# A change to a kernel

A Trainium2 kernel in Tile. Each change is traced through the code before it is run; then its result is given, and at the end why.

## The inputs

From the reference program:

~~~python
D_MODEL = 1024
BATCH = 1
SEQ = 256
DEPTH = 2
GRID_W = 64
CTX_LEN = 256
EPS = 1e-6
ROPE_THETA = 10000.0
Q_BLOCK = 128
LRU_WIDTH = 512
LRU_BLOCKS = 8
LRU_BLOCK = LRU_WIDTH // LRU_BLOCKS
CONV_W = 4
LRU_C = 8.0
MLA_HEADS = 8
MLA_Q_RANK = 256
MLA_KV_RANK = 128
MLA_NOPE = 64
MLA_ROPE = 32
MLA_V = 64
MLA_SCALE = (MLA_NOPE + MLA_ROPE) ** -0.5
GQA_HEADS = 8
GQA_KV_HEADS = 2
GQA_GROUP = GQA_HEADS // GQA_KV_HEADS
GQA_DIM = 64
GQA_SCALE = GQA_DIM ** -0.5
N_BRANCH = 3
BRANCH_W = 512
N_GROUPS = 4
EXPERTS_PER_GROUP = 8
N_EXPERTS = N_GROUPS * EXPERTS_PER_GROUP
TOP_K = 2
D_EXPERT = 256
KV_SIZES = (LRU_WIDTH, MLA_KV_RANK, MLA_ROPE, GQA_KV_HEADS * GQA_DIM, GQA_KV_HEADS * GQA_DIM)
Q_SIZES = (LRU_WIDTH, MLA_Q_RANK, GQA_HEADS * GQA_DIM, N_BRANCH * D_MODEL)
KV_SIDE = LRU_WIDTH + MLA_KV_RANK + MLA_ROPE + 2 * GQA_KV_HEADS * GQA_DIM
D_IN = KV_SIDE + LRU_WIDTH + MLA_Q_RANK + GQA_HEADS * GQA_DIM + N_BRANCH * D_MODEL
~~~

The reference program's inputs, by name, type and shape:

~~~text
x: float32 [1, 256, 1024]
c: float32 [1, 1024]
ctx: float32 [1, 256, 1024]
c_ctx: float32 [1024]
w_mod: float32 [2, 1024, 6144]
b_mod: float32 [2, 6144]
g_mix: float32 [2, 1024]
g_ffn: float32 [2, 1024]
w_in: float32 [2, 1024, 5280]
conv_w: float32 [2, 4, 512]
conv_b: float32 [2, 512]
lru_wa: float32 [2, 2, 8, 64, 64]
lru_ba: float32 [2, 2, 512]
lru_wi: float32 [2, 2, 8, 64, 64]
lru_bi: float32 [2, 2, 512]
lru_lambda: float32 [2, 2, 512]
mla_gq: float32 [2, 256]
mla_wuq: float32 [2, 256, 768]
mla_gkv: float32 [2, 128]
mla_wukv: float32 [2, 128, 1024]
gqa_gq: float32 [2, 64]
gqa_gk: float32 [2, 64]
w_branch: float32 [2, 3, 512, 1024]
w_out: float32 [2, 1024, 1024]
moe_wg: float32 [2, 1024, 4]
moe_bg: float32 [2, 4]
moe_we: float32 [2, 1024, 32]
moe_be: float32 [2, 32]
moe_w1: float32 [2, 32, 1024, 256]
moe_w3: float32 [2, 32, 1024, 256]
moe_w2: float32 [2, 32, 256, 1024]
g_final: float32 [1024]
~~~

## The kernel

This version passes the check below. Parts that the changes do not touch are left out, as marked.

~~~python
import math
import numpy as np
import concourse.bass as bass
import concourse.tile as tile
from concourse import mybir
F32 = mybir.dt.float32
F32R = mybir.dt.float32r
BF16 = mybir.dt.bfloat16
I32 = mybir.dt.int32
AF = mybir.ActivationFunctionType
ALU = mybir.AluOpType
AX = mybir.AxisListType.X
PSUM = bass.MemoryType.PSUM
D, SEQ, CTX, DEPTH = 1024, 256, 256, 2
EPS = 1e-6
CAP = 64
NE = 32
W_BLOCKS = [(0, 256), (256, 256), (512, 160), (672, 256), (928, 256), (1184, 256),
            (1440, 256), (1696, 256), (1952, 256)] + [(2208 + 256 * i, 256) for i in range(12)]
W_OFF = {}
_o = 0
for _c, _n in W_BLOCKS:
    W_OFF[_c] = (_o, _n)
    _o += 8 * _n
CI, CPM, CPG, CON, COH, CTR, CRT, CIO, CSL = 0, 128, 256, 384, 416, 448, 576, 1600, 1856
NC = 1872 + 32
SGM, SGF, SCW, SCB, SBA, SBI, SLM, SGQ, SGKV, SHQ, SHK, SBM, SBR, SWR = (
    0, 8, 16, 32, 36, 44, 52, 60, 62, 63, 64, 65, 113, 114)
NS = 114 + 8 * 36
class Net:
    def __init__(self, tc, ap, dbg=None):
        self.tc, self.nc, self.ap, self.dbg = tc, tc.nc, ap, dbg or {}
        self.fallback, self.nw, self.na = True, 3, (19, 20)
        self.wcnt = self.nx = 0
        self.nb1 = 16
    def ps(self, tag, shape=(128, 512), dt=F32, name=None):
        return self.pp.tile(list(shape), dt, tag=tag, name=name or "ps_" + tag)
    def tiny(self, shape, dt=F32, name="ty"):
        return self.ty.tile(list(shape), dt, name=name)
    def tiny1(self, shape, dt=F32, name="ty"):
        return self.ty1.tile(list(shape), dt, name=name)
    def dump(self, name, ap):
        if name in self.dbg:
            self.nc.sync.dma_start(self.dbg[name], ap)
    def mark(self, name, ins):
        if hasattr(self, "marks"):
            self.marks.append((name, ins.ins.name))
    def dumpi(self, name, i, ap):
        if name in self.dbg:
            self.nc.sync.dma_start(self.dbg[name][:, i, :], ap)
    def wblock(self, src, shape):
        n = self.wcnt % (self.nw + self.nx)
        self.wcnt += 1
        if n < self.nw:
            t = self.wp.tile([128, 2048], F32, tag="w", name="wblk")
        else:
            t = self.mo.tile([128, 2048], F32, tag="wx", name="wblk", bufs=self.nx)
        n = int(np.prod(shape))
        v = t[:, :n]
        if len(shape) == 2:
            v = v.rearrange("p (a b) -> p a b", b=shape[1])
        elif len(shape) == 3:
            v = v.rearrange("p (a b c) -> p a b c", b=shape[1], c=shape[2])
        if src is not None:
            self.nc.sync.dma_start(v, src)
        return v
    def win(self, l, c):
        off, n = W_OFF[c]
        return self.wblock(self.ap["w_in"][l, :, off:off + 8 * n].rearrange("p (k c) -> p k c", c=n), (8, n))
    def rsqrt(self, out, ms, shape):
        v = self.nc.vector
        y, t = out, self.tiny(shape, name="nt")
        v.tensor_scalar(y.bitcast(I32), ms.bitcast(I32), -0.5, 1597463007.0, op0=ALU.mult, op1=ALU.add)
        for _ in range(3):
            v.tensor_tensor(t, y, y, op=ALU.mult)
            v.scalar_tensor_tensor(t, t, -0.5, ms, op0=ALU.mult, op1=ALU.mult)
            v.scalar_tensor_tensor(y, t, 1.5, y, op0=ALU.add, op1=ALU.mult)
    def bcast_rows(self, ps, cols):
        for t, c in enumerate(cols):
            self.nc.tensor.transpose(ps[:, 128 * t:128 * t + 128], c, self.ident)
    def stat(self, p, j, off, T):
        sq = self.sqp.tile([128, 512], F32, tag="sq", name="sq")
        self.nc.scalar.activation(sq[:, :T], self.xT[:, j, off:off + T], AF.Square)
        q = j % 4
        self.nc.tensor.matmul(p[32 * q:32 * q + 32, :T], self.ones32, sq[:, :T], start=j < 4, stop=j >= 4)
    def rows(self):
        return self.sqp.tile([128, 512], F32, tag="rows", name="rows")
    def rstd(self, p, T, rows=None):
        nc, TT = self.nc, T // 128
        if rows is None:
            rows = self.rows()
            nc.vector.tensor_copy(rows[:, :T], p[:, :T])
        pc = self.ps("t", (128, 4, 128))
        for t in range(TT):
            nc.tensor.transpose(pc[:, t, :], rows[:, 128 * t:128 * t + 128], self.ident)
        ss = self.tiny([128, TT], name="ss")
        nc.vector.reduce_sum(ss, pc[:, :TT, :].rearrange("p t (c r) -> p t c r", r=32)[:, :, :, 0], axis=AX)
        ms = self.tiny([128, TT], name="ms")
        nc.vector.tensor_scalar(ms, ss, 1.0 / D, EPS, op0=ALU.mult, op1=ALU.add)
        r = self.tiny([128, TT], name="rs")
        self.rsqrt(r, ms, [128, TT])
        return r
    def rstd_b(self, r, T):
        pb = self.ps("m")
        self.bcast_rows(pb, [r[:, t:t + 1].to_broadcast([128, 128]) for t in range(T // 128)])
        return pb
    def norm(self, pb, off, T, G, SH, j, out):
        nc = self.nc
        for s in range(T // 256):
            r = 1 - s if T == 512 else 0
            c = slice(256 * s, 256 * s + 256)
            nc.vector.scalar_tensor_tensor(out[:, c], self.xT[:, j, off:off + T][:, c], G[:, j, r:r + 1], pb[:, c],
                                           op0=ALU.mult, op1=ALU.mult)
            nc.scalar.activation(out[:, c], out[:, c], AF.Identity, bias=SH[:, j, r:r + 1])
    def norm_split(self, pb, G, SH, j, hi, lo):
        nc = self.nc
        t = self.sqp.tile([128, 512], F32, tag="sq", name="hf")
        for s in range(2):
            c, sh = slice(256 * s, 256 * s + 256), SH[:, j, 1 - s:2 - s]
            nc.vector.scalar_tensor_tensor(t[:, c], self.xT[:, j, c], G[:, j, 1 - s:2 - s], pb[:, c],
                                           op0=ALU.mult, op1=ALU.mult)
            if j % 2:
                nc.scalar.activation(hi[:, c], t[:, c], AF.Identity, bias=sh)
                nc.vector.scalar_tensor_tensor(lo[:, c], t[:, c], sh, hi[:, c].bitcast(F32),
                                               op0=ALU.add, op1=ALU.subtract)
            else:
                nc.scalar.activation(t[:, c], t[:, c], AF.Identity, bias=sh)
        if j % 2 == 0:
            self.split(t, hi, lo, nc.gpsimd)
    def split(self, src, hi, lo, eng=None):
        self.nc.scalar.activation(hi, src, AF.Copy)
        if eng is None:
            self.nc.vector.tensor_tensor(lo, src, hi.bitcast(F32), op=ALU.subtract)
        else:
            self.gtt(lo, src, hi.bitcast(F32), ALU.subtract)
    def gtt(self, out, a, b, op):
        self.nc.gpsimd.tensor_tensor(out, a, b, op=op)
    def gcopy(self, out, a):
        self.nc.gpsimd.tensor_scalar(out, a, 1.0, None, op0=ALU.mult)
    def wsplit(self, w, c0, nk, m=128, eng=None):
        parts = []
        for k0 in range(0, nk, 4):
            t = self.mx.tile([128, 2, 4, 128], F32R, tag="sp", name="spl")
            hi, lo = t[:, 0, :, :m], t[:, 1, :, :m]
            self.split(w[:, k0:k0 + 4, c0:c0 + m], hi, lo, eng)
            parts += [(hi[:, k], lo[:, k]) for k in range(4)]
        return parts
    def dense(self, p, w, x, cs, first=True, last=True, mark=None):
        nk = len(x)
        for k in range(nk):
            (hi, lo), (xh, xl) = w[k], x[k]
            i = self.nc.tensor.matmul(p, hi, xh[:, cs], start=first and k == 0, stop=False)
            if k == 0 and mark:
                self.mark(mark, i)
            self.nc.tensor.matmul(p, hi, xl[:, cs], start=False, stop=False)
            self.nc.tensor.matmul(p, lo, xh[:, cs], start=False, stop=last and k == nk - 1)
    def gr(self, tag, name, dt=F32, shape=(128, 512)):
        return self.mx.tile(list(shape), dt, tag=tag, name=name)
    def gl(self, tag, name, dt=F32):
        return self.mx.tile([128, self.Tq], dt, tag="b" if tag == "a" and self.Tq == 256 else tag, name=name)
    def mod_steps(self, l, b):
        st = {}
        def step(k):
            if k == 0:
                st["p"] = self.ps("d")
            p = st["p"]
            w = self.wblock(self.ap["w_mod"][l, 128 * k:128 * k + 128, 2048 * b:2048 * b + 2048], (2048,))
            for c in range(4):
                self.nc.tensor.matmul(p[32 * c:32 * c + 32, :], self.csil[:, k, :], w[:, 512 * c:512 * c + 512],
                                      start=k == 0, stop=k == 7)
            if k == 7:
                self.mod_end(l, b, p)
        return [lambda k=k: step(k) for k in range(8)]
    def mod_first(self, l):
        nc, st = self.nc, {}
        def step(h, k2):
# ... lines 177 to 207 left out
            m = self.sqp.tile([128, 512], F32, tag="rows", name="mrow")
# ... lines 209 to 221 left out
    def mod_end(self, l, b, p):
        nc = self.nc
        m = self.sqp.tile([128, 512], F32, tag="rows", name="mrow")
        nc.vector.tensor_copy(m, p)
        pt = self.ps("t", (128, 4, 128))
# ... lines 227 to 229 left out
        src = pt.rearrange("p j (c q) -> p c j q", q=32)
# ... lines 231 to 256 left out
    def gain(self, sc, g):
        for r in range(2):
            self.nc.vector.scalar_tensor_tensor(sc[:, :, r], sc[:, :, r], 1.0, g, op0=ALU.add, op1=ALU.mult)
    def proj(self, tag, w, c0, m, cs, hT, mark=None, xs=None):
        p = self.ps(tag)
        self.dense(p[:m, cs], self.wsplit(w, c0, 8, m), hT, xs or cs, mark=mark)
        return p
    def mixer(self, l, pb):
# ... lines 265 to 270 left out
        L, A, Z = slice(lo, 512), slice(0, 512), slice(0, Tq)
# ... lines 272 to 282 left out
        def xsplit(kh, i):
            return self.wsplit(w[i // 2][:, 4 * kh:4 * kh + 4], 128 * (i % 2), 4)
# ... lines 285 to 291 left out
        def domods(n):
            for _ in range(min(n, len(mods))):
                mods.pop(0)()
        bd = []
        for i in range(4):
            t = self.mx.tile([128, 4, 128], F32, tag="z" if full else "a", name="bd")
# ... lines 298 to 319 left out
        wuq = self.mx.tile([128, 2, 768], F32, tag="wuq", name="wuq")
        nc.sync.dma_start(wuq, ap["mla_wuq"][l].rearrange("(k p) c -> p k c", p=128))
        wukv = self.mx.tile([128, 1024], F32, tag="wukv", name="wukv")
# ... lines 323 to 325 left out
        def lru(i2):
            A_, G_ = {}, {}
            T = self.gr("lt", "lt", F32, (128, 4, 512))
# ... lines 329 to 362 left out
        def sq_of(p, cs):
            q = self.sqp.tile([128, 512], F32, tag="sq", name="sqn")
            s.activation(q[:, cs], p[:, cs], AF.Square)
            return q
        def tok_major(rows, parts):
            pc = self.ps("t", (128, 4, 128))
            for t in range(4):
                n = parts(t)
                if n:
                    nc.tensor.transpose(pc[:, t, :n], rows[:n, 128 * t:128 * t + 128], self.ident[:n, :n])
            return pc
        def rope_in(x, n, perm, cs, sn, eng):
            pr = self.ps("m")
            nc.tensor.matmul(pr[:n, :256], perm[:n, :n], x[:n], start=True, stop=True)
            a = self.sqp.tile([128, 512], F32, tag="sq", name="ra")
            v.tensor_tensor(a[:n, :256], pr[:n, :256], sn[:n], op=ALU.mult)
            if eng is v:
                v.tensor_tensor(x[:n], x[:n], cs[:n], op=ALU.mult)
            else:
                self.gtt(x[:n], x[:n], cs[:n], ALU.mult)
            v.tensor_tensor(x[:n], x[:n], a[:n, :256], op=ALU.add)
# ... lines 384 to 390 left out
        rows = self.sqp.tile([128, 512], F32, tag="rows", name="rows")
# ... lines 392 to 408 left out
        ms = self.tiny([128, 4, 2], name="mms")
# ... lines 410 to 414 left out
        pb = self.ps("m")
        self.bcast_rows(pb, [mrs[:, t, 0:1].to_broadcast([128, 128]) for t in range(4)])
        v.tensor_tensor(ckv, ckv, pb, op=ALU.mult)
# ... lines 418 to 420 left out
        def gates(i2):
            w = self.win(l, 928 + 256 * i2)
            for i in (2 * i2, 2 * i2 + 1):
                p = self.proj("acc", w, 128 * (i % 2), 128, L, hT)
                a, x = self.gl("z", "ga"), self.gl("gt", "gx")
                s.activation(x, p[:, L], AF.Copy)
                s.activation(a, p[:, L], AF.Square, scale=0.044715 ** 0.5)
                v.scalar_tensor_tensor(a, a, 1.0, x, op0=ALU.add, op1=ALU.mult)
                s.activation(a, a, AF.Tanh, scale=0.7978845608028654)
                v.scalar_tensor_tensor(a, a, 1.0, x, op0=ALU.add, op1=ALU.mult)
                gel.append(a)
# ... lines 432 to 468 left out
        def softmax(pS, n, rs):
            nb = self.tiny([128, 1], name="nb")
            v.reduce_max(nb, pS[:, :n], axis=AX, negate=True)
            v.tensor_tensor(nb, nb, rs, op=ALU.mult)
            P = self.gr("a", "P")
            sm_ = self.tiny([128, 1], name="sm")
            s.activation(P[:, :n], pS[:, :n], AF.Exp, bias=nb, scale=rs, accum_out=sm_)
            r = self.tiny([128, 1], name="r")
            v.reciprocal(r, sm_)
            v.tensor_scalar(P[:, :n], P[:, :n], r, None, op0=ALU.mult)
            return P
        def attend(qk, vcols, po, rs):
            for st in range(t0 // 2, 2):
# ... lines 482 to 491 left out
                for c2 in range(nk // 256):
                    PT = []
# ... lines 494 to 508 left out
        def y_split(ys):
            out = []
            for i in range(4):
                hi, lw = self.gl("y", "yh", F32R), self.gl("y", "yl", F32R)
                self.split(ys[:, i], hi, lw)
                out.append((hi, lw))
            return out
        steps = [(0, j) for j in range(8)]
        def fill(y, n):
            for _ in range(n):
                b, j = steps.pop(0)
                merge(b, j, y)
                domods(-(-len(mods) // (24 - 8 * b - j)))
# ... lines 522 to 528 left out
        for i in range(4):
# ... lines 530 to 536 left out
            V = self.gr("a", "V", F32, (128, 4, 128))
# ... lines 538 to 542 left out
            QT = [self.gl("a", "QT") for _ in range(2)]
            KT = KTs[i % 2]
# ... lines 545 to 568 left out
        rows = self.sqp.tile([128, 512], F32, tag="rows", name="rows")
        v.tensor_copy(rows[:32, :], pa[:32, :])
        pc = tok_major(rows, lambda t: 32)
        ms = self.tiny([128, 4, 2], name="kms")
# ... lines 573 to 577 left out
        gvT = self.gr("a", "gvT")
        s.activation(gvT, p, AF.Copy)
        pb = self.ps("m")
        for t in range(4):
            for hh in range(2):
                nc.tensor.matmul(pb[64 * hh:64 * hh + 64, 128 * t:128 * t + 128],
                                 krs[:, t, hh:hh + 1].to_broadcast([128, 64]), self.ident, start=True, stop=True)
        v.tensor_tensor(gk, gk, pb, op=ALU.mult)
        kh, kl = [[self.gr("a", "gk" + n, F32R) for _ in range(2)] for n in "hl"]
        for kv in range(2):
            r, o = slice(64 * kv, 64 * kv + 64), slice(64 - 64 * kv, 128 - 64 * kv)
            self.split(gk[r], kh[kv][r], kl[kv][r])
            s.activation(kh[kv][o], gk[r], AF.Copy)
            self.gcopy(kl[kv][o], kl[kv][r].bitcast(F32))
        gq = []
        pa = self.ps("m")
        for i in range(4):
# ... lines 595 to 599 left out
            s.activation(x, p[:, L], AF.Identity, scale=self.gqs[l][:, 2:3])
            nc.tensor.matmul(pa[32 * i:32 * i + 32, L], self.onesh, q[:, L], start=True, stop=True)
            gq.append(x)
        rows = self.sqp.tile([128, 512], F32, tag="rows", name="rows")
        v.tensor_copy(rows[:, L], pa[:, L])
        pc = tok_major(rows, lambda t: 128 if t >= t0 else 0)
        ms = self.tiny([128, 4, 8], name="qms")
        v.tensor_scalar(ms[:, t0:].rearrange("p t (c r) -> p t c r", r=2),
                        pc[:, t0:, :].rearrange("p t (c r) -> p t c r", r=32)[:, :, :, 0:2],
                        1.0 / 64, EPS, op0=ALU.mult, op1=ALU.add)
        qrs = self.tiny([128, 4, 8], name="qrs")
        self.rsqrt(qrs[:, t0:], ms[:, t0:], [128, 4 - t0, 8])
        pv_ = self.ps("t", (128, 4, 128))
        for t in range(4):
            nc.tensor.transpose(pv_[:, t, :], gvT[:, 128 * t:128 * t + 128], self.ident)
        gv = self.gr("a", "gv", F32, (128, 4, 128))
        s.activation(gv, pv_, AF.Copy)
        for i in range(4):
            rope_in(gq[i][:, Tq - 256:], 128, self.permG, self.cosG, self.sinG, g)
        steps += [(1, j) for j in range(8)]
        y2 = self.gr("lt", "y2", F32, (128, 4, Tq))
        for i in range(4):
            po = self.ps("o")
            kv = i // 2
            qk = []
            for hh in range(2):
                q = self.gl("a", "qs", F32R)
                r, o = slice(64 * hh, 64 * hh + 64), slice(64 - 64 * hh, 128 - 64 * hh)
                self.split(gq[i][r], q[r], q[o])
                qk.append([(q, kh[kv]), (q[r], kl[kv][r])])
            attend(qk, lambda c, hh: gv[:, c, 64 * kv:64 * kv + 64], po, lambda t, hh: qrs[:, t, 2 * i + hh:2 * i + hh + 1])
            v.tensor_copy(y2[:, i], po[:, L])
            fill(y1, 2)
        y2 = y_split(y2)
        steps += [(2, j) for j in range(8)]
        fill(y2, 8)
        domods(99)
        T2 = 512 if l == 0 else 256
        x2 = 512 - T2
        pst, prt = self.ps("m"), self.ps("o")
        def tail(j):
            self.stat(pst, j, x2, T2)
            for r in range(T2 // 256):
                nc.tensor.matmul(prt[:36, 256 * r:256 * r + 256], self.wrg[l][:, 1 - r if T2 == 512 else 0, j, :],
                                 self.xT[:, j, x2 + 256 * r:x2 + 256 * r + 256], start=j + r == 0, stop=j == 7,
                                 skip_group_check=True)
        for j in range(8):
            if j % 2 == 0:
                w = self.wblock(ap["w_out"][l, :, 2048 * (j // 2):2048 * (j // 2) + 2048]
                                .rearrange("p (k c) -> p k c", c=256), (8, 256))
            p = self.proj("acc", w, 128 * (j % 2), 128, L, zs, f"wo{j}", Z)
            self.residual(j, p, lo, Tq, lo, M[:, 16:24, :])
            if j:
                tail(j - 1)
        tail(7)
        return pst, prt
    def residual(self, j, p, plo, T, xlo, G):
        for s in range(T // 256):
            x = self.xT[:, j, xlo + 256 * s:xlo + 256 * s + 256]
            r = 1 if xlo + 256 * s < 256 else 0
            self.nc.vector.scalar_tensor_tensor(x, p[:, plo + 256 * s:plo + 256 * s + 256], G[:, j, r:r + 1], x,
                                                op0=ALU.mult, op1=ALU.add)
    def route(self, l, p, rs, T):
        nc = self.nc
        v, s, g = nc.vector, nc.scalar, nc.gpsimd
        TT = T // 128
        lt = self.sqp.tile([128, 512], F32, tag="rows", name="lgT")
        s.activation(lt[:36, :T], p[:36, :T], AF.Copy)
        pt = self.ps("t", (128, 4, 128))
        for t in range(TT):
            nc.tensor.transpose(pt[:, t, :36], lt[:36, 128 * t:128 * t + 128], self.ident[:36, :36])
        Lg = self.tiny1([128, TT, 36], name="Lg")
        for t in range(TT):
            r = (1 if t < 2 else 0) if T == 512 else 0
            v.scalar_tensor_tensor(Lg[:, t, :], pt[:, t, :36], rs[:, t:t + 1], self.rrow[l][:, r, :],
                                   op0=ALU.mult, op1=ALU.add)
        gl, el = Lg[:, :, 0:4], Lg[:, :, 4:36]
        def b(x, n):
            return x[:, :, None].to_broadcast([128, TT, n])
        def io(n):
            return self.iota[:, None, :n].to_broadcast([128, TT, n])
        def first(eq, n, nm):
            cand = self.tiny1([128, TT, n], name=nm + "c")
            v.scalar_tensor_tensor(cand, eq, -64.0, io(n), op0=ALU.mult, op1=ALU.add)
            i = self.tiny1([128, TT], name=nm + "i")
            v.tensor_reduce(i, cand, axis=AX, op=ALU.min)
            oh = self.tiny1([128, TT, n], name=nm + "o")
            v.tensor_tensor(oh, cand, b(i, n), op=ALU.is_equal)
            return i, oh
# ... lines 689 to 702 left out
        v.tensor_tensor(tmp, el.rearrange("p t (g e) -> p t g e", e=8), goh[:, :, :, None].to_broadcast([128, TT, 4, 8]),
                        op=ALU.mult)
        es = self.tiny1([128, TT, 8], name="es")
        v.reduce_sum(es, tmp.rearrange("p t g e -> p t e g"), axis=AX)
        m1 = self.tiny1([128, TT], name="m1")
        v.reduce_max(m1, es, axis=AX)
        d1 = self.tiny1([128, TT, 8], name="d1")
        v.tensor_tensor(d1, es, b(m1, 8), op=ALU.subtract)
        eq1 = self.tiny1([128, TT, 8], name="eq1")
        v.tensor_scalar(eq1, d1, 0.0, None, op0=ALU.is_ge)
# ... lines 713 to 718 left out
        i2, _ = first(eq2, 8, "b")
        kp = self.mo.tile([128, 4, TT], F32, tag="kp", name="kp")
# ... lines 721 to 727 left out
        ek = self.mo.tile([128, 2, TT], F32, tag="ek", name="ek")
        for k, i in enumerate((i1, i2)):
            v.scalar_tensor_tensor(ek[:, k, :], gi, 8.0, i, op0=ALU.mult, op1=ALU.add)
        v.tensor_scalar(ek, ek, 576.0, None, op0=ALU.add)
# ... lines 732 to 742 left out
        rk = self.mo.tile([128, 2, TT], F32, tag="rk", name="rk")
# ... lines 744 to 749 left out
        mci = self.mo.tile([128, 1], I32, tag="mci", name="mci")
        v.tensor_scalar(mci, mc, -0.498, None, op0=ALU.add)
        return kp, ek, rk, mci
    def keys(self, kp, ek, rk, T):
        nc, TT = self.nc, T // 128
        v = nc.vector
        a = self.tiny([128, 2, TT], name="ka")
        v.tensor_scalar(a, rk, 0.0, -1e6, op0=ALU.is_lt, op1=ALU.mult)
# ... lines 758 to 762 left out
        kr = self.mo.tile([128, 4, T], F32, tag="krow", name="krow")
        for i in range(4):
            p = self.ps("t")
            self.bcast_rows(p, [kp[:, i, t:t + 1].to_broadcast([128, 128]) for t in range(TT)])
            nc.scalar.activation(kr[:, i, :T], p[:, :T], AF.Copy)
        return kr
    def experts(self, l, T, xlo, hh, kp, krow):
        nc = self.nc
        v, s, g = nc.vector, nc.scalar, nc.gpsimd
        TT = T // 128
        GF = self.modT[l][:, 40:48, :]
        ap = self.ap
        XG, W, H, CB, OB = {}, {}, {}, {}, {}
        def load(P):
            def blk(n, e, k):
                return self.wblock(ap[n][l, e].rearrange("(p k) f -> p k f", k=k), (k, 2048 // k))
            es = (2 * P, 2 * P + 1)
            W[P] = [[blk(n, e, k) for e in es] for n, k in (("moe_w1", 8), ("moe_w3", 8), ("moe_w2", 2))]
        def gather(q):
            kq = self.tiny([128, 2, TT], name="kq")
            v.tensor_scalar(kq, kp[:, 0:2, :], float(-256 * q), None, op0=ALU.add)
            G = self.mo.tile([128, TT, 256], F32R, tag="G", name="G", bufs=1)
            for t in range(TT):
                v.tensor_scalar(G[:, t, :], self.iota, kq[:, 0, t:t + 1], None, op0=ALU.is_equal)
                v.scalar_tensor_tensor(G[:, t, :], self.iota, kq[:, 1, t:t + 1], G[:, t, :].bitcast(F32),
                                       op0=ALU.is_equal, op1=ALU.add)
            xg = self.mo.tile([128, 8, 256], F32, tag="xg", name="xg", bufs=2)
            for j2 in range(4):
                p = self.ps("acc", (128, 2, 256))
                for jj in range(2):
                    j = 2 * j2 + jj
                    n = 0
                    for part in range(2):
                        for t in range(TT):
                            nc.tensor.matmul(p[:, jj, :], hh[part][:, t, j, :], G[:, t, :],
                                             start=n == 0, stop=n == 2 * TT - 1)
                            n += 1
                s.activation(xg[:, 2 * j2:2 * j2 + 2, :], p, AF.Copy)
            XG[q] = xg
        def combiner(P):
            sid = self.sid[:, P:P + 1]
            Cp = self.mo.tile([128, T], F32R, tag="C", name="C", bufs=4)
            v.tensor_scalar(Cp[:, :T], krow[:, 0, :T], sid, None, op0=ALU.is_equal)
            v.scalar_tensor_tensor(Cp[:, :T], krow[:, 1, :T], sid, Cp[:, :T].bitcast(F32),
                                   op0=ALU.is_equal, op1=ALU.add)
            pw = self.tiny([128, 2], name="pw")
            for k in range(2):
                junk = self.sqp.tile([128, 512], F32, tag="sq", name="junk")
                v.scalar_tensor_tensor(junk[:, :T], krow[:, k, :T], sid, krow[:, 2 + k, :T],
                                       op0=ALU.is_equal, op1=ALU.mult, accum_out=pw[:, k:k + 1])
            pw1 = self.tiny([128, 1], name="pw1")
            v.tensor_scalar(pw1, pw[:, 0:1], pw[:, 1:2], 0.5, op0=ALU.add, op1=ALU.mult)
            CB[P] = Cp, pw1
        def up(P):
            combiner(P)
            xg, ws = XG[P // 2], W[P]
            ph = self.ps("s", (128, 2, 256))
            for w3 in range(2):
                for k in range(8):
                    for i in range(2):
                        c0 = 128 * (P % 2) + 64 * i
                        ii = nc.tensor.matmul(ph[64 * i:64 * i + 64, w3, :], xg[:, k, c0:c0 + 64],
                                              ws[w3][i][:, k, :], start=k == 0, stop=k == 7)
                        if k + i + w3 == 0:
                            self.mark(f"P{P}", ii)
            th = self.mo.tile([128, 256], F32, tag="th", name="th", bufs=2)
            s.activation(th, ph[:, 0, :], AF.Tanh, scale=0.5)
            v.scalar_tensor_tensor(th, th, 1.0, ph[:, 0, :], op0=ALU.add, op1=ALU.mult)
            he = self.mo.tile([128, 256], F32, tag="he", name="he", bufs=2)
            v.scalar_tensor_tensor(he, th, CB[P][1], ph[:, 1, :], op0=ALU.mult, op1=ALU.mult)
            H[P] = he
        def down(P):
            he, ws = H.pop(P), W.pop(P)
            pt = self.ps("t", (128, 2, 128))
            hv = he.rearrange("p (f k) -> p k f", k=2)
            for k in range(2):
                nc.tensor.transpose(pt[:, k, :], hv[:, k, :], self.ident)
            hT = self.mo.tile([128, 2, 128], F32, tag="heT", name="heT", bufs=2)
            v.tensor_copy(hT, pt)
            ob = [self.mo.tile([128, 1024], F32R, tag="ob", name="ob", bufs=6) for _ in range(2)]
            for half in range(2):
                po = self.ps("o" if half == 0 else "m")
                for k in range(2):
                    for i in range(2):
                        nc.tensor.matmul(po[64 * i:64 * i + 64, :], hT[:, k, 64 * i:64 * i + 64],
                                         ws[2][i][:, k, 512 * half:512 * half + 512], start=k == 0, stop=k == 1)
                cs = slice(512 * half, 512 * half + 512)
                self.split(po, ob[0][:, cs], ob[1][:, cs])
            OB[P] = ob
        def combine(Ps, tail=None):
            o, c = [OB.pop(P) for P in Ps], [CB.pop(P) for P in Ps]
            m = 2 * len(Ps)
            for j in range(8):
                p = self.ps("acc")
                for n in range(m):
                    nc.tensor.matmul(p[:, :T], o[n // 2][n % 2][:, 128 * j:128 * j + 128], c[n // 2][0][:, :T],
                                     start=n == 0, stop=n == m - 1)
                self.residual(j, p, 0, T, xlo, GF)
                if tail:
                    tail(j)
        for P in range(16):
# ... lines 864 to 871 left out
            if P % 2 == 0:
                if P:
                    down(P - 1)
            elif P < 15:
                if q:
                    combine((2 * q - 2, 2 * q - 1))
# ... lines 878 to 884 left out
    def moe_end(self, l):
# ... lines 886 to 891 left out
        def tail(j):
            for t in range(2):
                nc.tensor.transpose(ps[t][j // 4][:, 128 * (j % 4):128 * (j % 4) + 128],
                                    self.xT[:, j, 256 + 128 * t:384 + 128 * t], self.ident)
        def end():
            ss = self.tiny([128, 2, 2], name="fss")
            for t in range(2):
                for h in range(2):
                    sq = self.sqp.tile([128, 512], F32, tag="sq", name="fsq")
# ... lines 901 to 906 left out
            for t in range(2):
                ot = self.mo.tile([128, 1024], F32, tag="ob", name="ot", bufs=6)
# ... lines 909 to 914 left out
    def moe(self, l, pst, prt):
        nc, tc = self.nc, self.tc
        v, s = nc.vector, nc.scalar
        T = 512 if l == 0 else 256
        xlo = 512 - T
        TT = T // 128
        M = self.modT[l]
        if l == DEPTH - 1:
            self.grow = self.mo.tile([128, D], F32, tag="grow", name="grow")
            nc.scalar.dma_start(self.grow, self.ap["gfin"].to_broadcast([128, D]))
        rs = self.rstd(pst, T)
        kp, ek, rk, mci = self.route(l, prt, rs, T)
        pb = self.rstd_b(rs, T)
        if l == 0:
            for m in self.mods1[0:]:
                m()
        hh = [self.mo.tile([128, TT, 8, 128], F32R, tag=f"hh{i}", name=f"hh{i}") for i in range(2)]
        for j4 in range(2):
            hb = [self.mo.tile([128, 2, 512], F32, tag="ob", name="hT2", bufs=6) for _ in range(2)]
            hT = [hb[j // 2][:, j % 2, :T] for j in range(4)]
            for j in range(4):
                self.norm(pb, xlo, T, M[:, 32:40, :], M[:, 24:32, :], 4 * j4 + j, hT[j])
            for t in range(TT):
                p = self.ps("acc", (128, 4, 16, 8))
                for jj in range(4):
                    nc.tensor.transpose(p[:, jj], hT[jj][:, 128 * t:128 * t + 128], self.ident)
                hi, lw = [h[:, t, :, 64 * j4:64 * j4 + 64] for h in hh]
                p = p.rearrange("p j a k -> p k (j a)")
                s.activation(hi, p, AF.Copy)
                f = self.sqp.tile([128, 8, 64], F32, tag="sq", name="hraw")
                s.activation(f, p, AF.Copy)
                self.gtt(lw, f, hi.bitcast(F32), ALU.subtract)
        krow = self.keys(kp, ek, rk, T)
        if l < DEPTH - 1:
            self.nrow = self.rows()
        self.experts(l, T, xlo, hh, kp, krow)
        if self.fallback:
            n = nc.values_load(mci[0:1, 0:1], min_val=0, max_val=8)
            with tc.If(n > 1):
                with tc.For_i(1, n, 1):
                    v.tensor_scalar(rk, rk, float(-CAP), None, op0=ALU.add)
                    krow2 = self.keys(kp, ek, rk, T)
                    self.experts(l, T, xlo, hh, kp, krow2)
    def build(self):
        nc, tc, ap = self.nc, self.tc, self.ap
        v, s, g = nc.vector, nc.scalar, nc.gpsimd
        import contextlib
        es = contextlib.ExitStack()
        with es:
            cp = es.enter_context(tc.tile_pool(name="cp", bufs=1))
            self.ty = es.enter_context(tc.tile_pool(name="ty", bufs=2))
            self.ty1 = es.enter_context(tc.tile_pool(name="ty1", bufs=1))
            sqp = es.enter_context(tc.tile_pool(name="sqp", bufs=1)).tile
            self.sqp = type("SQ", (), {"tile": staticmethod(
                lambda sh, dt, tag, name: sqp(sh, dt, tag=tag, name=name, bufs={"sq": 3, "rows": 1}[tag]))})
            self.wp = es.enter_context(tc.tile_pool(name="wp", bufs=self.nw))
            self.pp = es.enter_context(tc.tile_pool(name="pp", bufs=1, space=PSUM))
            _t = self.pp.tile
            nb = {"acc": 2, "s": 2, "t": 1, "o": 1, "m": 1, "d": 1}
            self.pp = type("PP", (), {"tile": staticmethod(lambda sh, dt, tag, name: _t(sh, dt, tag=tag, name=name, bufs=nb[tag]))})
            cin = cp.tile([128, 16], F32, name="cin")
            nc.scalar.dma_start(cin, ap["cvec"])
            self.cp = cp
            self.cst = cst = cp.tile([128, NC], F32, name="cst")
            nc.scalar.dma_start(cst[:, :CTR], ap["consts"][:, :CTR])
            self.small = [cp.tile([128, NS], F32, name=f"small{l}") for l in range(DEPTH)]
            nc.scalar.dma_start(self.small[0], ap["small"][0])
            self.ident = cst[:, CI:CI + 128]
            self.permM = cst[:, CPM:CPM + 128]
            self.permG = cst[:, CPG:CPG + 128]
            self.ones32 = cst[:, CON:CON + 32]
            self.onesh = cst[:, COH:COH + 32]
            self.cosM, self.sinM, self.cosG, self.sinG = [cst[:, CRT + 256 * i:CRT + 256 * i + 256] for i in range(4)]
            self.iota = cst[:, CIO:CIO + 256]
            self.sid = cst[:, CSL:CSL + 16]
            th = cp.tile([128, 16], F32, name="cth")
            s.activation(th, cin[:, 0:16], AF.Tanh, scale=0.5)
            v.scalar_tensor_tensor(th, th, 1.0, cin[:, 0:16], op0=ALU.add, op1=ALU.mult)
            self.csil = cp.tile([128, 8, 32], F32, name="csil")
            v.tensor_scalar(self.csil[:, :, 0], th[:, 0:8], 0.5, None, op0=ALU.mult)
            v.tensor_scalar(self.csil[:, :, 1:], th[:, 8:16][:, :, None].to_broadcast([128, 8, 31]), 0.5, None,
                            op0=ALU.mult)
            self.modT = [cp.tile([128, 48, 2], F32, name=f"modT{l}") for l in range(DEPTH)]
            self.wrg = [cp.tile([128, 2 - l, 8, 36], F32, name=f"wrg{l}") for l in range(DEPTH)]
            self.rrow = [cp.tile([128, 2, 36], F32, name=f"rrow{l}") for l in range(DEPTH)]
            self.xT = cp.tile([128, 8, 512], F32, name="xT")
            for l in range(DEPTH):
                with tc.tile_pool(name="mx", bufs=1) as mx:
                    mt = mx.tile
                    nbm = {"h": 16, "y": 8, "z": 8, "a": self.na[l], "b": self.nb1, "lt": 1, "gt": 2, "sp": 3,
                           "wuq": 1, "wukv": 1}
                    self.mx = type("MX", (), {"tile": staticmethod(
                        lambda sh, dt, tag, name, bufs=None: mt(sh, dt, tag=tag, name=name, bufs=nbm[tag]))})
                    if l == 0:
                        pb = self.load_x()
                    else:
                        pb = self.rstd_b(self.rstd(None, 512, self.nrow), 512)
                    pst, prt = self.mixer(l, pb)
                self.dump(f"xm{l}", self.xT)
                with tc.tile_pool(name="mo", bufs=1) as mo:
                    self.mo = mo
                    self.wcnt, self.nx = 0, (4, 7)[l]
                    self.moe(l, pst, prt)
                self.wcnt = self.nx = 0
                self.dump(f"xe{l}", self.xT)
    def load_x(self):
        nc, ap = self.nc, self.ap
        src = [ap["ctx"][0, 0:128], ap["ctx"][0, 128:256], ap["x"][0, 0:128], ap["x"][0, 128:256]]
        pst = self.ps("m")
        xs = []
        for h in range(2):
            for t in range(4):
                x = self.gr("y", "xs")
                nc.sync.dma_start(x, src[t][:, 512 * h:512 * h + 512])
                xs.append(x)
        for j in range(8):
            p = self.ps("acc", (128, 4, 128))
            for t in range(4):
                nc.tensor.transpose(p[:, t, :], xs[4 * (j // 4) + t][:, 128 * (j % 4):128 * (j % 4) + 128], self.ident)
            (nc.vector.tensor_copy if j % 2 else nc.scalar.copy)(self.xT[:, j, :].rearrange("p (t q) -> p t q", q=128), p)
        for j in range(8):
            self.stat(pst, j, 0, 512)
        return self.rstd_b(self.rstd(pst, 512), 512)
    def late_consts(self):
        nc, ap, cp, cst = self.nc, self.ap, self.cp, self.cst
        v = nc.vector
        nc.sync.dma_start(cst[:, CTR:], ap["consts"][:, CTR:])
        nc.sync.dma_start(self.small[1], ap["small"][1])
        self.tri = cp.tile([128, 128], BF16, name="tri")
        v.tensor_copy(self.tri, cst[:, CTR:CTR + 128])
        self.onesb = cp.tile([128, 128], BF16, name="onesb")
        v.memset(self.onesb, 1.0)
        self.lru_sp, self.lru_sn, self.hba, self.hbi, self.gqs = [], [], [], [], []
        for l in range(DEPTH):
            self.prep_cols(cp, l)
    def prep_cols(self, cp, l):
        nc = self.nc
        v, s = nc.vector, nc.scalar
        sm = self.small[l]
        lam = sm[:, SLM:SLM + 8]
        a = cp.tile([128, 8], F32, name=f"la{l}")
        v.tensor_scalar(a, lam, -1.0, None, op0=ALU.mult)
        v.tensor_tensor(a, a, lam, op=ALU.min)
        e = cp.tile([128, 8], F32, name=f"le{l}")
        s.activation(e, a, AF.Exp)
        d = cp.tile([128, 8], F32, name=f"ld{l}")
# ... lines 1061 to 1064 left out
        acc = cp.tile([128, 8], F32, name=f"lc{l}")
# ... lines 1066 to 1071 left out
        m = cp.tile([128, 8], F32, name=f"lm{l}")
        v.tensor_scalar(m, lam, -1.0, 0.0, op0=ALU.mult, op1=ALU.max)
        v.scalar_tensor_tensor(acc, acc, 2.0, m, op0=ALU.mult, op1=ALU.add)
        sp = cp.tile([128, 8], F32, name=f"lsp{l}")
        v.tensor_scalar(sp, acc, 2.0, None, op0=ALU.mult)
        self.lru_sp.append(sp)
        sn = cp.tile([128, 8], F32, name=f"lsn{l}")
        v.tensor_scalar(sn, acc, -4.0, None, op0=ALU.mult)
        self.lru_sn.append(sn)
        hb = cp.tile([128, 16], F32, name=f"hb{l}")
        v.tensor_scalar(hb, sm[:, SBA:SBA + 16], 0.5, None, op0=ALU.mult)
        self.hba.append(hb[:, 0:8])
        self.hbi.append(hb[:, 8:16])
        gq = cp.tile([128, 3], F32, name=f"gqs{l}")
        v.tensor_scalar(gq[:, 0:2], sm[:, SGQ:SGQ + 2], 96 ** -0.5, None, op0=ALU.mult)
        v.tensor_scalar(gq[:, 2:3], sm[:, SHQ:SHQ + 1], 0.125, None, op0=ALU.mult)
        self.gqs.append(gq)
def _rope(n, rot):
    f32 = np.float32
    rows = n // 64
    row = np.repeat(np.arange(rows), 64).astype(f32)
    col = np.tile(np.arange(64), rows).astype(f32)
    q = rot // 4
    fr = (f32(10000.0) ** (-np.arange(q, dtype=f32) / f32(q))).astype(f32)
    ang = np.concatenate([row[:, None] * fr, col[:, None] * fr], -1)
    return np.cos(ang).astype(f32), np.sin(ang).astype(f32)
def _consts():
    c = np.zeros((128, NC), np.float32)
    p = np.arange(128)
    c[p, CI + p] = 1.0
    for base, rot in ((CPM, 32), (CPG, 64)):
# ... lines 1103 to 1111 left out
    for i, rot in enumerate((32, 64)):
# ... lines 1113 to 1115 left out
        c[:, CRT + 512 * i + 256:CRT + 512 * i + 512] = sn.T[p % h]
    c[:, CIO:CIO + 256] = np.arange(256)
    c[:, CSL:CSL + 16] = p[:, None] + 128 * np.arange(16)
    return c
def _cols(a):
    a = np.asarray(a)
    return a.reshape(-1, 128).T
def prepare(I):
    I = {k: np.asarray(a) for k, a in I.items()}
    ins = {"consts": _consts()}
    small = np.zeros((DEPTH, 128, NS), np.float32)
    w_in = np.empty((DEPTH, 128, 8 * 5280), np.float32)
    bd = np.zeros((DEPTH, 128, 2, 2, 4, 128), np.float32)
    for l in range(DEPTH):
        sm = small[l]
        sm[:, SGM:SGM + 8] = _cols(I["g_mix"][l])
# ... lines 1132 to 1145 left out
        sm[4:36, SBR] = I["moe_be"][l]
        wr = sm[:, SWR:SWR + 288].reshape(128, 8, 36)
        wr[:, :, :4] = I["moe_wg"][l].reshape(8, 128, 4).transpose(1, 0, 2)
        wr[:, :, 4:] = I["moe_we"][l].reshape(8, 128, 32).transpose(1, 0, 2)
        sm[:, SWR:SWR + 288] = wr.reshape(128, 288)
        wi = I["w_in"][l].reshape(8, 128, -1)
        for c, (off, n) in W_OFF.items():
            w_in[l, :, off:off + 8 * n] = wi[:, :, c:c + n].transpose(1, 0, 2).reshape(128, 8 * n)
        for gi, nm in enumerate(("lru_wa", "lru_wi")):
            for d in range(2):
                for b in range(8):
                    h = b % 2
                    bd[l, 64 * h:64 * h + 64, gi, d, b // 2, 64 * h:64 * h + 64] = I[nm][l, d, b]
    ins["small"] = small
    ins["w_in"] = w_in
    ins["lru_bd"] = bd.reshape(DEPTH, 128, 2048)
    ins["w_out"] = np.ascontiguousarray(
        I["w_out"].reshape(DEPTH, 8, 128, 4, 256).transpose(0, 2, 3, 1, 4)).reshape(DEPTH, 128, 8192)
    ins["cvec"] = np.ascontiguousarray(np.concatenate(
        [_cols(I["c"][0]), _cols(I["c_ctx"])], 1))
    ins["gfin"] = I["g_final"].reshape(1, D)
    q = I["mla_wuq"].reshape(DEPTH, 256, 8, 96)
    ins["mla_wuq"] = np.concatenate([q[..., :64].reshape(DEPTH, 256, 512), q[..., 64:].reshape(DEPTH, 256, 256)], -1)
    q = I["mla_wukv"].reshape(DEPTH, 128, 8, 128)
    ins["mla_wukv"] = np.concatenate([q[..., :64].reshape(DEPTH, 128, 512), q[..., 64:].reshape(DEPTH, 128, 512)], -1)
    for k in ("x", "ctx", "w_mod", "w_branch", "moe_w1", "moe_w3", "moe_w2"):
        ins[k] = np.ascontiguousarray(I[k])
    return ins
def kernel(**inputs):
    import concourse.bacc as _bacc
    from concourse.bass_utils import run_bass_kernel_spmd as _run
    ins = prepare(inputs)
    nc = _bacc.Bacc("TRN2", target_bir_lowering=False, num_devices=1)
    ap = {k: nc.dram_tensor(k, a.shape, mybir.dt.from_np(a.dtype), kind="ExternalInput").ap() for k, a in ins.items()}
    ap["out"] = nc.dram_tensor("out_0_dram", (1, SEQ, D), F32, kind="ExternalOutput").ap()
    with tile.TileContext(nc) as tc:
        net = Net(tc, ap)
        net.build()
    r = _run(nc, [ins], core_ids=[0])
    return r.results[0]["out_0_dram"]
~~~

## The check

Each version is built for the chip and then run in the instruction-level simulator with its race detector on. The run must end, and the outputs must be finite and agree with the reference within bounds. A version can fail by a data race, a semaphore race, a deadlock, NaN or inf, wrong values, a read of memory that it has not written, or a refusal by the build. The simulator fills memory that was never written with NaN and refuses most reads of bytes that still belong to an earlier tile. Tile gives a tile its slot at its first write; tiles of one tag take their slots in the order in which the code first writes them, while other ready work may be reordered; a deadlock over slots is found when the kernel is built.

## Change 1, to the kernel above

~~~diff
--- before.py
+++ after.py
@@ -33,6 +33,7 @@
         self.fallback, self.nw, self.na = True, 3, (19, 20)
         self.wcnt = self.nx = 0
         self.nb1 = 16
+        self.nxs, self.npre = (2, 7), 7
     def ps(self, tag, shape=(128, 512), dt=F32, name=None):
         return self.pp.tile(list(shape), dt, tag=tag, name=name or "ps_" + tag)
     def tiny(self, shape, dt=F32, name="ty"):
@@ -54,7 +55,9 @@
         if n < self.nw:
             t = self.wp.tile([128, 2048], F32, tag="w", name="wblk")
         else:
-            t = self.mo.tile([128, 2048], F32, tag="wx", name="wblk", bufs=self.nx)
+            t = self.wx.tile([128, 2048], F32, tag="wx", name="wblk", bufs=self.nx)
+        return self.wfill(t, src, shape)
+    def wfill(self, t, src, shape):
         n = int(np.prod(shape))
         v = t[:, :n]
         if len(shape) == 2:
@@ -83,20 +86,33 @@
         self.nc.scalar.activation(sq[:, :T], self.xT[:, j, off:off + T], AF.Square)
         q = j % 4
         self.nc.tensor.matmul(p[32 * q:32 * q + 32, :T], self.ones32, sq[:, :T], start=j < 4, stop=j >= 4)
+    def stat_add(self, p, j, off, T):
+        nc = self.nc
+        sq = self.rows() if j == 0 else self.sqp.tile([128, 512], F32, tag="sq", name="sq")
+        nc.scalar.activation(sq[:, :T], self.xT[:, j, off:off + T], AF.Square)
+        if j == 0:
+            self.ssum = sq
+        elif j < 7:
+            self.gtt(self.ssum[:, :T], self.ssum[:, :T], sq[:, :T], ALU.add)
+        else:
+            for t in range(T // 128):
+                for i, q in enumerate((self.ssum, sq)):
+                    nc.tensor.matmul(p[:, t:t + 1], q[:, 128 * t:128 * t + 128], self.ones32[:, :1],
+                                     start=i == 0, stop=i == 1)
     def rows(self):
         return self.sqp.tile([128, 512], F32, tag="rows", name="rows")
-    def rstd(self, p, T, rows=None):
+    def row_sums(self, rows, T):
         nc, TT = self.nc, T // 128
-        if rows is None:
-            rows = self.rows()
-            nc.vector.tensor_copy(rows[:, :T], p[:, :T])
         pc = self.ps("t", (128, 4, 128))
         for t in range(TT):
             nc.tensor.transpose(pc[:, t, :], rows[:, 128 * t:128 * t + 128], self.ident)
         ss = self.tiny([128, TT], name="ss")
         nc.vector.reduce_sum(ss, pc[:, :TT, :].rearrange("p t (c r) -> p t c r", r=32)[:, :, :, 0], axis=AX)
+        return ss
+    def rstd(self, ss, T):
+        TT = T // 128
         ms = self.tiny([128, TT], name="ms")
-        nc.vector.tensor_scalar(ms, ss, 1.0 / D, EPS, op0=ALU.mult, op1=ALU.add)
+        self.nc.vector.tensor_scalar(ms, ss[:, :TT], 1.0 / D, EPS, op0=ALU.mult, op1=ALU.add)
         r = self.tiny([128, TT], name="rs")
         self.rsqrt(r, ms, [128, TT])
         return r
@@ -631,18 +647,26 @@
             v.tensor_copy(y2[:, i], po[:, L])
             fill(y1, 2)
         y2 = y_split(y2)
+        self.ma_end()
         steps += [(2, j) for j in range(8)]
-        fill(y2, 8)
+        self.pre = []
+        for _ in range(8):
+            fill(y2, 1)
+            self.preload(l)
         domods(99)
         T2 = 512 if l == 0 else 256
         x2 = 512 - T2
         pst, prt = self.ps("m"), self.ps("o")
         def tail(j):
-            self.stat(pst, j, x2, T2)
+            self.stat_add(pst, j, x2, T2)
+            if j % 2 == 0:
+                return
             for r in range(T2 // 256):
-                nc.tensor.matmul(prt[:36, 256 * r:256 * r + 256], self.wrg[l][:, 1 - r if T2 == 512 else 0, j, :],
-                                 self.xT[:, j, x2 + 256 * r:x2 + 256 * r + 256], start=j + r == 0, stop=j == 7,
-                                 skip_group_check=True)
+                for i in range(2):
+                    nc.tensor.matmul(prt[64 * i:64 * i + 36, 256 * r:256 * r + 256],
+                                     self.wrg[l][:, 1 - r if T2 == 512 else 0, j - 1 + i, :],
+                                     self.xT[:, j - 1 + i, x2 + 256 * r:x2 + 256 * r + 256], start=j + r == 1,
+                                     stop=j == 7, skip_group_check=True)
         for j in range(8):
             if j % 2 == 0:
                 w = self.wblock(ap["w_out"][l, :, 2048 * (j // 2):2048 * (j // 2) + 2048]
@@ -653,6 +677,16 @@
                 tail(j - 1)
         tail(7)
         return pst, prt
+    def eblock(self, l, i):
+        P, n, e = i // 6, i % 6 // 2, i % 2
+        k = (8, 8, 2)[n]
+        return (self.ap[("moe_w1", "moe_w3", "moe_w2")[n]][l, 2 * P + e].rearrange("(p k) f -> p k f", k=k),
+                (k, 2048 // k))
+    def preload(self, l):
+        i = len(self.pre)
+        if l and i < self.npre:
+            t = self.wx.tile([128, 2048], F32, tag="wx", name="wblk", bufs=self.nx)
+            self.pre.append(self.wfill(t, *self.eblock(l, i)))
     def residual(self, j, p, plo, T, xlo, G):
         for s in range(T // 256):
             x = self.xT[:, j, xlo + 256 * s:xlo + 256 * s + 256]
@@ -664,10 +698,12 @@
         v, s, g = nc.vector, nc.scalar, nc.gpsimd
         TT = T // 128
         lt = self.sqp.tile([128, 512], F32, tag="rows", name="lgT")
-        s.activation(lt[:36, :T], p[:36, :T], AF.Copy)
+        self.nc.gpsimd.memset(lt[:100, :T], 0.0)
+        for i in range(2):
+            s.activation(lt[64 * i:64 * i + 36, :T], p[64 * i:64 * i + 36, :T], AF.Copy)
         pt = self.ps("t", (128, 4, 128))
         for t in range(TT):
-            nc.tensor.transpose(pt[:, t, :36], lt[:36, 128 * t:128 * t + 128], self.ident[:36, :36])
+            nc.tensor.matmul(pt[:, t, :36], lt[:100, 128 * t:128 * t + 128], self.fold[:100], start=True, stop=True)
         Lg = self.tiny1([128, TT, 36], name="Lg")
         for t in range(TT):
             r = (1 if t < 2 else 0) if T == 512 else 0
@@ -774,10 +810,8 @@
         ap = self.ap
         XG, W, H, CB, OB = {}, {}, {}, {}, {}
         def load(P):
-            def blk(n, e, k):
-                return self.wblock(ap[n][l, e].rearrange("(p k) f -> p k f", k=k), (k, 2048 // k))
-            es = (2 * P, 2 * P + 1)
-            W[P] = [[blk(n, e, k) for e in es] for n, k in (("moe_w1", 8), ("moe_w3", 8), ("moe_w2", 2))]
+            bs = [self.pre.pop(0) if self.pre else self.wblock(*self.eblock(l, i)) for i in range(6 * P, 6 * P + 6)]
+            W[P] = [bs[0:2], bs[2:4], bs[4:6]]
         def gather(q):
             kq = self.tiny([128, 2, TT], name="kq")
             v.tensor_scalar(kq, kp[:, 0:2, :], float(-256 * q), None, op0=ALU.add)
@@ -999,23 +1033,30 @@
             self.rrow = [cp.tile([128, 2, 36], F32, name=f"rrow{l}") for l in range(DEPTH)]
             self.xT = cp.tile([128, 8, 512], F32, name="xT")
             for l in range(DEPTH):
+                self.wcnt, self.nx = 0, 0
                 with tc.tile_pool(name="mx", bufs=1) as mx:
-                    mt = mx.tile
+                    right = [contextlib.ExitStack() for _ in range(2)]
+                    ma = right[0].enter_context(tc.tile_pool(name="ma", bufs=1, side="right"))
                     nbm = {"h": 16, "y": 8, "z": 8, "a": self.na[l], "b": self.nb1, "lt": 1, "gt": 2, "sp": 3,
                            "wuq": 1, "wukv": 1}
+                    own = {t: ma.tile if t in ("lt", "wuq", "wukv") or t == "a" and l else mx.tile for t in nbm}
+                    def ma_end():
+                        right[0].close()
+                        self.wx = right[1].enter_context(tc.tile_pool(name="wx", bufs=1, side="right"))
+                        self.nx = self.nxs[l]
+                    self.ma_end = ma_end
                     self.mx = type("MX", (), {"tile": staticmethod(
-                        lambda sh, dt, tag, name, bufs=None: mt(sh, dt, tag=tag, name=name, bufs=nbm[tag]))})
+                        lambda sh, dt, tag, name, bufs=None: own[tag](sh, dt, tag=tag, name=name, bufs=nbm[tag]))})
                     if l == 0:
                         pb = self.load_x()
                     else:
-                        pb = self.rstd_b(self.rstd(None, 512, self.nrow), 512)
+                        pb = self.rstd_b(self.rstd(self.row_sums(self.nrow, 512), 512), 512)
                     pst, prt = self.mixer(l, pb)
                 self.dump(f"xm{l}", self.xT)
                 with tc.tile_pool(name="mo", bufs=1) as mo:
                     self.mo = mo
-                    self.wcnt, self.nx = 0, (4, 7)[l]
                     self.moe(l, pst, prt)
-                self.wcnt = self.nx = 0
+                right[1].close()
                 self.dump(f"xe{l}", self.xT)
     def load_x(self):
         nc, ap = self.nc, self.ap
@@ -1034,7 +1075,9 @@
             (nc.vector.tensor_copy if j % 2 else nc.scalar.copy)(self.xT[:, j, :].rearrange("p (t q) -> p t q", q=128), p)
         for j in range(8):
             self.stat(pst, j, 0, 512)
-        return self.rstd_b(self.rstd(pst, 512), 512)
+        rows = self.rows()
+        nc.vector.tensor_copy(rows, pst)
+        return self.rstd_b(self.rstd(self.row_sums(rows, 512), 512), 512)
     def late_consts(self):
         nc, ap, cp, cst = self.nc, self.ap, self.cp, self.cst
         v = nc.vector
@@ -1042,6 +1085,8 @@
         nc.sync.dma_start(self.small[1], ap["small"][1])
         self.tri = cp.tile([128, 128], BF16, name="tri")
         v.tensor_copy(self.tri, cst[:, CTR:CTR + 128])
+        self.fold = cp.tile([128, 36], F32, name="fold")
+        v.tensor_tensor(self.fold, self.ident[:, :36], self.ident[:, 64:100], op=ALU.add)
         self.onesb = cp.tile([128, 128], BF16, name="onesb")
         v.memset(self.onesb, 1.0)
         self.lru_sp, self.lru_sn, self.hba, self.hbi, self.gqs = [], [], [], [], []
~~~

### Trace

1. The hunks in the diff's order.
- `__init__`: adds `nxs=(2,7)` and `npre=7`.
- `wblock`: the `wx` tag moves from pool `mo` to pool `self.wx`, and the fill is factored out as `wfill`.
- `stat_add`: new; uses tags `rows` and `sq`, GpSimd adds, and matmuls into columns `t` of PSUM tag `m`. `row_sums` and `rstd` are split.
- Mixer end: `ma_end()`, eight `fill(y2, 1)` each followed by `preload(l)`, and a `tail` with paired router matmuls into partitions 0..35 and 64..99 of tag `o`.
- `eblock` and `preload`: up to seven `wx` tiles in layer 1.
- `route`: memset, two copies, and a matmul against `fold`.
- `load`: takes blocks from `self.pre` first.
- `build`: right-side pools `ma`, then `wx`; `wcnt` is reset only at the layer start.
- `load_x` and `late_consts`: the new `rstd` form, and `fold`.

2. `stat_add`: does the result mean what `rstd` expects? For j=0, `ssum` is a `rows` tile holding squares. For j=1..6, `gtt` adds `sq`, SBUF to SBUF, legal on GpSimd. For j=7, each t runs two matmuls with stationary [128,128] and moving `ones32[:, :1]`, giving output [128,1]. The start at t=1 clears the bank's bits, but the t=0 group is already finished and its data stays. The sum of both covers all eight j. The old code read row 0 of each 32-row group, so column 0 of `ones32` carries the sum. `rstd` then reads `ss[:, :TT]` from PSUM as one VectorE input, written by those matmuls. The scale is the same `1.0 / D`. This closes.

3. Does the single `rows` slot block between j=0 and j=7? Printed users include the `mrow` of the mods drained by `domods(99)` (before), `lgT` in `route` (after), and the `rows` of the attention stages (before). No printed user falls inside the span.

4. Paired router matmuls. `tail` returns on even j, so the trips are j=1,3,5,7. `start=j + r == 1` holds only for j=1, r=0, for both i. i=0 writes partitions 0..35 (quadrants 0 and 1), and i=1 writes 64..99 (quadrants 2 and 3). The PSUM page of the Trainium skill says a `first_mm` clears the bank's bits on the quadrants written. So for T2=512 the r=1 columns find clear bits at j=1 and overwrite. At j=3 both column halves accumulate. The two groups use different quadrants, so neither start harms the other. At j=7 the last pair, 6 and 7, is added. Sound.

5. `route`. The memset writes `lt[:100, :T]`; the copies replace 0..35 and 64..99; 36..63 stay zero. The matmul has K=100, stationary [100,128], moving `fold[:100]` [100,36], output [128,36]. `fold[p,c]` is 1 for p=c and p=64+c, so it sums the halves. `fold` is written in `late_consts` from `ident`. The VectorE add has both inputs starting at partition 0. Legal and right.

6. Pools. At `ma_end` the `lt` tile `y2` has already been read by `y_split`. Tags `wuq` and `wukv` leave too. In layer 1 tag `a` leaves; `gl("a", ...)` maps to `b` there because Tq is 256. Whether `merge` draws from `a` is in left-out lines. Space: layer 0 trades `lt` 8 KiB, `wuq` 6 KiB and `wukv` 4 KiB for 16 KiB. Layer 1 trades a larger amount (`a` at 20 × 2 KiB more) for 56 KiB. No growth shows.

7. Layer 0 experts with fewer slots: `nw + nx` is now 3+2=5, yet `load(P)` takes six blocks. Does a block wait for itself? The rotation gives block k the tag of block k-5, whose release can free a slot for it. Block 5 (second w2) waits for block 0 (first w1), which `up(0)` releases using only blocks 0..3. `down(0)` then uses 4 and 5. The next P's block 6 waits for block 1, also released by `up(0)`. No cycle follows from the printed lines.

8. Layer 1: who holds `wx` slots? `ma_end` sets `self.nx = self.nxs[1] = 7`. `preload(1)` allocates when `i < self.npre`.
- After fill 1: `pre` has 1 tile.
- After fill 4: 4 tiles.
- After fill 7: 7 tiles.
- After fill 8: i=7, nothing is added.

All seven have tag `wx` with `bufs=self.nx` = 7, and each is written by its `dma_start` in `wfill`. Any `wx` block that `merge` takes in between has its readers there and can release. The seven preloaded tiles do not release before their readers, which are `up`/`down` of the experts: `load(0)` pops 0..5, `load(1)` pops 6.

9. Does anything ask for an eighth slot before those readers? The `w_out` loop does `w = self.wblock(ap["w_out"]...)` at j=0,2,4,6, four blocks. `wblock` computes `n = self.wcnt % (self.nw + self.nx)`, which is modulo 10, and `if n < self.nw` sends only residues 0, 1, 2 to `wp`. Inside that loop `wcnt` advances by one per block; `proj`, `residual`, `stat_add` and `tail` take none. `preload` does not advance it. Whatever the residue c on entry, the values c, c+1, c+2, c+3 mod 10 are four different residues, and only three lie below 3. Best case c=0: blocks 0, 1, 2 use `wp`, and block 3 (j=6) goes to `self.wx.tile(... tag="wx", bufs=7)`. For c=5 even the first block does. The hidden count in `merge` therefore does not matter.

10. Follow that block. It is first written after the seven preloads of the same tag, and all seven slots are theirs. Freeing one needs block 0, read by `up(0)`: `nc.tensor.matmul(ph..., xg[:, k, c0:c0 + 64], ws[w3][i][:, k, :]...)`. `xg` comes from `gather`, from `hh`, from `norm` over `xT`, with `rs` needing `stat_add` at j=7. That needs `residual(7, ...)`, whose `p` comes from `proj` on the `w_out` block of j=6. That block waits for the slot. The cycle is closed by data on every schedule. Reordering ready work cannot help, since the first-write order within a tag is fixed.

11. Could the loads escape by another holder releasing? `W[P]` for P=0 is filled only in `experts`, and the printed code has no read of `self.pre` tiles before that. The tiles have readers, so they are not released early as dead. Layer 0 has no preload (`if l and ...`), so the cycle is in layer 1 only, but the build traces both layers.

12. Remaining places. `self.pre` has seven entries, used up by `load(1)`. The fallback loop then calls `wblock`. `right[1].close()` comes after `moe`, in right-side order. `load_x` copies `pst` into `rows`, then `row_sums`; this matches the old path.

13. Weighing: arithmetic, PSUM flags and the fold close. The slot cycle in layer 1 is certain, independent of hidden lines, and met when the kernel is built. A hidden `merge` using a closed pool is only possible. The forecast is a deadlock over tag `wx`.

Verdict before the run: it deadlocks (chance of passing: 4 in 100).

### Result

The version deadlocked.

~~~text
DeadlockException: Deadlock detected!
Tile wblk_13146 (needed by I-13147, InstDMACopy from kernel.py::68) is waiting for a slot of tag 'wx' of pool 'wx' (bufs=7); all of that tag's slots are held by wblk_12853, wblk_12910, wblk_12969, wblk_13026, wblk_13030, wblk_13087, wblk_13144.
Tile wblk_14058 (needed by I-14059, InstDMACopy from kernel.py::68) is waiting for a slot of tag 'w' of pool 'wp' (bufs=3); all of that tag's slots are held by wblk_13852, wblk_13854, wblk_13856.
If the tiles on a line above must be live at the same time, raise bufs= for their tag or give some of them another tag.
  line 1226, in kernel: with tile.TileContext(nc) as tc:
~~~

## Trying a fix

Steps 8 to 10 found it: seven preloads hold the `bufs=7` slots named in the first line, and wblk_13146 is a `w_out` block sent there by `self.nx = self.nxs[l]`. The second line, tag `w`, likely follows from it. The mixer must keep its blocks in `wp`, as before the change.

~~~diff
--- before.py
+++ after.py
@@ -686,5 +686,5 @@
         i = len(self.pre)
         if l and i < self.npre:
-            t = self.wx.tile([128, 2048], F32, tag="wx", name="wblk", bufs=self.nx)
+            t = self.wx.tile([128, 2048], F32, tag="wx", name="wblk", bufs=self.nxs[l])
             self.pre.append(self.wfill(t, *self.eblock(l, i)))
     def residual(self, j, p, plo, T, xlo, G):
@@ -1044,5 +1044,4 @@
                         right[0].close()
                         self.wx = right[1].enter_context(tc.tile_pool(name="wx", bufs=1, side="right"))
-                        self.nx = self.nxs[l]
                     self.ma_end = ma_end
                     self.mx = type("MX", (), {"tile": staticmethod(
@@ -1056,4 +1055,5 @@
                 with tc.tile_pool(name="mo", bufs=1) as mo:
                     self.mo = mo
+                    self.wcnt, self.nx = 0, self.nxs[l]
                     self.moe(l, pst, prt)
                 right[1].close()
~~~

With `nx` 0 in the mixer, every `w_out` block uses `wp`, so no mixer block waits for a preload. In layer 1 `wcnt` 0 sends expert blocks 7, 8 and 9 to `wp` and block 10 to `wx`, after `up(0)` can release. Slot totals stay 5 and 10. The left-out merge blocks return to three slots, as in the passing kernel. A fault hidden behind the deadlock, in numbers or pool reuse, is the main risk. Chance of passing: 85 in 100.

The patched version passed the check.

The run confirms that keeping mixer blocks out of `wx` cures the fault for the check; the patched version was not run on a chip. All seven preloads stay, while the mixer gives up the extra `wx` blocks, in layer 0 too. "seven preloads hold" is false: `wblk_13026` and `wblk_13030` are too close for a fill between. "is a `w_out` block" is false too: all seven preloads are first written before any `w_out` block, and they would then hold all seven slots. `wblk_13146` likely belongs to `merge`. "must keep its blocks in `wp`" is stricter than the rule: enough spare `wx` slots for the mixer's blocks would also serve. The `wcnt` reset was not tested alone.

## Why change 1 failed

By the slot rule and the code, the slot of a tile that is read frees only after the tile's last reader. The preloads' readers are in `experts`, which needs the mixer's result, so no mixer block may depend on their slots. Before the change `nx` was 0 throughout the mixer and expert blocks were loaded only afterwards. The blocks inside the remaining fills count as well as those of the `w_out` loop; which `merge` block stays held rests on left-out lines.

On a chip. The build stops while the instructions are being ordered, so no program exists and nothing reaches a chip.

The trace in hindsight. The forecast of a deadlock over `wx` was right. The deciding steps that hold are 8, in that preloaded tiles stay until `up` and `down`, and 9, in that the mixer still draws from the tag.

Step 10 is false in "all seven slots are theirs": the spacing of the holders leaves at most six preloads. Its waiter, the `w_out` block of j=6, is wrong too: every preload is first written before the `w_out` blocks and none can release, so a `w_out` block could wait only behind seven preloads. Step 8's "has its readers there and can release" rested on left-out `merge` and is likely false for one holder. Step 9's "The hidden count in `merge` therefore does not matter" is false for which block waits first. The patched version removes both the shortage in the fills and the derived one at `w_out`, so its pass does not tell them apart.

To carry over. When a prefetch takes slots of a tag that the current phase also draws from, count the slots left for every remaining block of that phase, the first fills included. Where the prefetched tiles are freed only after the phase ends, the slots left over must be enough for those blocks, or the blocks must come from another tag.
